# Adaptive-modulation projection on TensorE rewritten with the conditioning vectors as stationary operand, four column-tiled partial sums, transposes back to channel layout and a VectorE reduction

A Trainium2 kernel in raw Bass, reviewed for correctness before it was run.

## The reference

~~~python
import math
import jax, jax.numpy as jnp
from jax import lax
import numpy as np
D_MODEL = 1024
BATCH = 1
SEQ = 128
DEPTH = 4
DEC_BATCH = 1
DEC_SEQ = 128
PAST_LEN = 128
GRID_W = 64
N_MIXERS = 3
N_DN = (DEPTH + 2) // 3
N_SC = (DEPTH + 1) // 3
N_NA = DEPTH // 3
N_DENSE = (DEPTH + 1) // 2
N_MOE = DEPTH // 2
DN_DK = 128
DN_DV = 128
DN_HEADS = D_MODEL // DN_DK
DN_CONV = 3
DN_CHUNK = 64
SC_CONV = 3
NA_HD = 64
NA_HEADS = D_MODEL // NA_HD
WIN_H = 8
WIN_W = 16
NA_QB = WIN_W
NA_KB = 2 * WIN_W
D_FF = 2816
N_EXPERTS = 8
TOP_K = 2
D_FF_EXPERT = 1408
EPS = 1e-6
NEG_INF = -1e30
kernel_name = "hybrid_diffusion_trunk_step"
def rms_norm(x, g):
    x32 = x.astype(jnp.float32)
    y = x32 * lax.rsqrt(jnp.mean(x32 * x32, axis=-1, keepdims=True) + EPS)
    return (y * g.astype(jnp.float32)).astype(x.dtype)
def l2_norm(x):
    x32 = x.astype(jnp.float32)
    return x32 * lax.rsqrt(jnp.sum(x32 * x32, axis=-1, keepdims=True) + EPS)
def modulate(x, g, shift, scale):
    return rms_norm(x, g) * (1 + scale) + shift
def conv_centred(x, w):
    k = w.shape[0]
    t = x.shape[1]
    p = k // 2
    xp = jnp.pad(x, ((0, 0), (p, p), (0, 0)))
    return sum(xp[:, j:j + t] * w[j] for j in range(k))
def chunk_gated_delta(q, k, v, g, beta, s0):
    b, h, t, dk = q.shape
    dv = v.shape[-1]
    c = DN_CHUNK
    n = t // c
    q = q.reshape(b, h, n, c, dk)
    k = k.reshape(b, h, n, c, dk)
    v = v.reshape(b, h, n, c, dv)
    g = jnp.cumsum(g.reshape(b, h, n, c), axis=-1)
    beta = beta.reshape(b, h, n, c)
    incl = jnp.tril(jnp.ones((c, c), dtype=bool))
    strict = jnp.tril(jnp.ones((c, c), dtype=bool), -1)
    diff = g[..., :, None] - g[..., None, :]
    decay = jnp.where(incl, jnp.exp(jnp.where(incl, diff, 0.0)), 0.0)
    kb = k * beta[..., None]
    a = jnp.where(strict, jnp.einsum('bhnid,bhnjd->bhnij', kb, k) * decay, 0.0)
    lower = a + jnp.eye(c, dtype=a.dtype)
    rhs = jnp.concatenate([v * beta[..., None], kb * jnp.exp(g)[..., None]], axis=-1)
    sol = lax.linalg.triangular_solve(lower, rhs, left_side=True, lower=True, unit_diagonal=True)
    u, w = sol[..., :dv], sol[..., dv:]
    qk = jnp.einsum('bhnid,bhnjd->bhnij', q, k) * decay
    def step(s, xs):
        q_c, k_c, u_c, w_c, g_c, qk_c = xs
        v_new = u_c - jnp.einsum('bhck,bhkv->bhcv', w_c, s)
        o_c = (jnp.einsum('bhck,bhkv->bhcv', q_c * jnp.exp(g_c)[..., None], s)
               + jnp.einsum('bhij,bhjv->bhiv', qk_c, v_new))
        g_last = g_c[..., -1:]
        s = (s * jnp.exp(g_last)[..., None]
             + jnp.einsum('bhck,bhcv->bhkv', k_c * jnp.exp(g_last - g_c)[..., None], v_new))
        return s, o_c
    xs = tuple(jnp.moveaxis(z, 2, 0) for z in (q, k, u, w, g, qk))
    s_final, o = lax.scan(step, s0, xs)
    o = jnp.moveaxis(o, 0, 2).reshape(b, h, t, dv)
    return o, s_final
def deltanet_mixer(h, s0, w_in, w_ab, conv_w, a_log, dt_bias, norm_g, w_out):
    b, t, _ = h.shape
    proj = h @ w_in
    qkv = jax.nn.silu(conv_centred(proj[..., :3 * D_MODEL], conv_w))
    z = proj[..., 3 * D_MODEL:]
    q, k, v = jnp.split(qkv, 3, axis=-1)
    def heads(x, d):
        return x.reshape(b, t, DN_HEADS, d).transpose(0, 2, 1, 3).astype(jnp.float32)
    q = l2_norm(heads(q, DN_DK)) * (DN_DK ** -0.5)
    k = l2_norm(heads(k, DN_DK))
    v = heads(v, DN_DV)
    ab = (h @ w_ab).astype(jnp.float32).reshape(b, t, 2, 2, DN_HEADS)
    g = -jnp.exp(a_log.astype(jnp.float32)) * jax.nn.softplus(ab[:, :, :, 0] + dt_bias.astype(jnp.float32))
    beta = jax.nn.sigmoid(ab[:, :, :, 1])
    g = g.transpose(0, 2, 3, 1)
    beta = beta.transpose(0, 2, 3, 1)
    s0 = s0.astype(jnp.float32)
    o_f, s_f = chunk_gated_delta(q, k, v, g[:, 0], beta[:, 0], s0[:, 0])
    def flip(x):
        return jnp.flip(x, axis=2)
    o_b, s_b = chunk_gated_delta(flip(q), flip(k), flip(v), flip(g[:, 1]), flip(beta[:, 1]), s0[:, 1])
    o = (o_f + flip(o_b)).transpose(0, 2, 1, 3)
    o = rms_norm(o, norm_g) * jax.nn.silu(z.reshape(b, t, DN_HEADS, DN_DV).astype(jnp.float32))
    out = o.reshape(b, t, D_MODEL).astype(h.dtype) @ w_out
    return out, jnp.stack([s_f, s_b], axis=1)
def shortconv_mixer(h, w_in, conv_w, w_out):
    bg, cg, u = jnp.split(h @ w_in, 3, axis=-1)
    return (bg * conv_centred(cg * u, conv_w)) @ w_out
def na_project(h, w_qkv, q_norm, k_norm):
    b, t, _ = h.shape
    q, k, v = jnp.split(h @ w_qkv, 3, axis=-1)
    def heads(x):
        return x.reshape(b, t, NA_HEADS, NA_HD).transpose(0, 2, 1, 3)
    return rms_norm(heads(q), q_norm), rms_norm(heads(k), k_norm), heads(v)
def merge_heads(o):
    b, h, t, d = o.shape
    return o.transpose(0, 2, 1, 3).reshape(b, t, h * d)
def na_context(h, w_qkv, q_norm, k_norm, w_out):
    q, k, v = na_project(h, w_qkv, q_norm, k_norm)
    s = jnp.einsum('bhqd,bhkd->bhqk', q, k).astype(jnp.float32) * (NA_HD ** -0.5)
    p = jax.nn.softmax(s, axis=-1).astype(v.dtype)
    o = jnp.einsum('bhqk,bhkd->bhqd', p, v)
    return merge_heads(o).astype(h.dtype) @ w_out, k, v
def na_latent(h, k_ctx, v_ctx, w_qkv, q_norm, k_norm, rpb, w_out):
    b, n, _ = h.shape
    rows = n // GRID_W
    kh = min(WIN_H, rows)
    ncb = GRID_W // NA_QB
    q, k, v = na_project(h, w_qkv, q_norm, k_norm)
    r = jnp.arange(rows)
    key_rows = jnp.clip(r - kh // 2, 0, rows - kh)[:, None] + jnp.arange(kh)
    c0 = jnp.arange(ncb) * NA_QB
    key_cols = jnp.clip(c0 - WIN_W // 2, 0, GRID_W - NA_KB)[:, None] + jnp.arange(NA_KB)
    q_cols = c0[:, None] + jnp.arange(NA_QB)
    col_start = jnp.clip(q_cols - WIN_W // 2, 0, GRID_W - WIN_W)[..., None]
    col_ok = (key_cols[:, None, :] >= col_start) & (key_cols[:, None, :] < col_start + WIN_W)
    mask = jnp.broadcast_to(col_ok[:, :, None, :], (ncb, NA_QB, kh, NA_KB)).reshape(ncb, NA_QB, kh * NA_KB)
    idx = (key_rows[:, None, :, None] * GRID_W + key_cols[None, :, None, :]).reshape(rows, ncb, kh * NA_KB)
    k_blk = jnp.take(k, idx, axis=2)
    v_blk = jnp.take(v, idx, axis=2)
    q_blk = q.reshape(b, NA_HEADS, rows, ncb, NA_QB, NA_HD)
    dr = key_rows - r[:, None] + (WIN_H - 1)
    dc = jnp.clip(key_cols[:, None, :] - q_cols[:, :, None] + (WIN_W - 1), 0, 2 * WIN_W - 2)
    bias = rpb[:, dr[:, None, None, :, None], dc[None, :, :, None, :]]
    bias = bias.reshape(NA_HEADS, rows, ncb, NA_QB, kh * NA_KB).astype(jnp.float32)
    scale = NA_HD ** -0.5
    s_loc = jnp.einsum('bhrcqd,bhrckd->bhrcqk', q_blk, k_blk).astype(jnp.float32) * scale + bias
    s_loc = jnp.where(mask, s_loc, NEG_INF)
    s_ctx = jnp.einsum('bhrcqd,bhld->bhrcql', q_blk, k_ctx).astype(jnp.float32) * scale
    p = jax.nn.softmax(jnp.concatenate([s_loc, s_ctx], axis=-1), axis=-1)
    nloc = kh * NA_KB
    o = (jnp.einsum('bhrcqk,bhrckd->bhrcqd', p[..., :nloc].astype(v.dtype), v_blk)
         + jnp.einsum('bhrcql,bhld->bhrcqd', p[..., nloc:].astype(v_ctx.dtype), v_ctx))
    o = o.reshape(b, NA_HEADS, n, NA_HD)
    return merge_heads(o).astype(h.dtype) @ w_out
def dense_ffn(h, w_gu, w_down):
    g, u = jnp.split(h @ w_gu, 2, axis=-1)
    return (jax.nn.silu(g) * u) @ w_down
def moe_ffn(h, router, w_gu, w_down):
    logits = (h @ router).astype(jnp.float32)
    top_v, top_i = lax.top_k(logits, TOP_K)
    w = jax.nn.softmax(top_v, axis=-1)
    combine = jnp.sum(jax.nn.one_hot(top_i, N_EXPERTS, dtype=jnp.float32) * w[..., None], axis=-2)
    gu = jnp.einsum('btd,edf->btef', h, w_gu)
    g, u = jnp.split(gu, 2, axis=-1)
    act = jax.nn.silu(g) * u * combine[..., None].astype(h.dtype)
    return jnp.einsum('btef,efd->btd', act, w_down)
def setup_inputs(seed: int = 0) -> dict:
    key = jax.random.key(seed)
    ks = iter(jax.random.split(key, 48))
    f32 = jnp.float32
    D = D_MODEL
    def nrm(shape, s):
        return jax.random.normal(next(ks), shape, f32) * s
    def gain(shape):
        return 1.0 + nrm(shape, 0.05)
    x_prompt = nrm((BATCH, SEQ, D), 1.0)
    x_sample = nrm((DEC_BATCH, DEC_SEQ, D), 1.0)
    state_dn = nrm((DEC_BATCH, N_DN, 2, DN_HEADS, DN_DK, DN_DV), 0.1)
    cache_na_k = nrm((DEC_BATCH, N_NA, NA_HEADS, PAST_LEN, NA_HD), 1.0)
    cache_na_v = nrm((DEC_BATCH, N_NA, NA_HEADS, PAST_LEN, NA_HD), 1.0)
    c = nrm((DEC_BATCH, D), 1.0)
    c_ctx = nrm((D,), 1.0)
    ada_w = nrm((DEPTH, D, 6 * D), D ** -0.5)
    ada_b = nrm((DEPTH, 6 * D), 0.02)
    norm_mix = gain((DEPTH, D))
    norm_ffn = gain((DEPTH, D))
    dn_w_in = nrm((N_DN, D, 4 * D), D ** -0.5)
    dn_w_ab = nrm((N_DN, D, 4 * DN_HEADS), D ** -0.5)
    dn_conv = nrm((N_DN, DN_CONV, 3 * D), DN_CONV ** -0.5)
    dn_a_log = jnp.log(jax.random.uniform(next(ks), (N_DN, 2, DN_HEADS), f32, 1.0, 16.0))
    dt = jnp.exp(jax.random.uniform(next(ks), (N_DN, 2, DN_HEADS), f32, math.log(1e-3), math.log(1e-1)))
    dn_dt_bias = dt + jnp.log(-jnp.expm1(-dt))
    dn_norm = gain((N_DN, DN_DV))
    dn_w_out = nrm((N_DN, D, D), D ** -0.5)
    sc_w_in = nrm((N_SC, D, 3 * D), D ** -0.5)
    sc_conv = nrm((N_SC, SC_CONV, D), SC_CONV ** -0.5)
    sc_w_out = nrm((N_SC, D, D), D ** -0.5)
    na_w_qkv = nrm((N_NA, D, 3 * D), D ** -0.5)
    na_q_norm = gain((N_NA, NA_HD))
    na_k_norm = gain((N_NA, NA_HD))
    na_rpb = nrm((N_NA, NA_HEADS, 2 * WIN_H - 1, 2 * WIN_W - 1), 0.1)
    na_w_out = nrm((N_NA, D, D), D ** -0.5)
    ff_w_gu = nrm((N_DENSE, D, 2 * D_FF), D ** -0.5)
    ff_w_down = nrm((N_DENSE, D_FF, D), D_FF ** -0.5)
    moe_router = nrm((N_MOE, D, N_EXPERTS), D ** -0.5)
    moe_w_gu = nrm((N_MOE, N_EXPERTS, D, 2 * D_FF_EXPERT), D ** -0.5)
    moe_w_down = nrm((N_MOE, N_EXPERTS, D_FF_EXPERT, D), D_FF_EXPERT ** -0.5)
    return {
        "x_prompt": x_prompt, "x_sample": x_sample,
        "state_dn": state_dn, "cache_na_k": cache_na_k, "cache_na_v": cache_na_v,
        "c": c, "c_ctx": c_ctx,
        "ada_w": ada_w, "ada_b": ada_b, "norm_mix": norm_mix, "norm_ffn": norm_ffn,
        "dn_w_in": dn_w_in, "dn_w_ab": dn_w_ab, "dn_conv": dn_conv, "dn_a_log": dn_a_log,
        "dn_dt_bias": dn_dt_bias, "dn_norm": dn_norm, "dn_w_out": dn_w_out,
        "sc_w_in": sc_w_in, "sc_conv": sc_conv, "sc_w_out": sc_w_out,
        "na_w_qkv": na_w_qkv, "na_q_norm": na_q_norm, "na_k_norm": na_k_norm,
        "na_rpb": na_rpb, "na_w_out": na_w_out,
        "ff_w_gu": ff_w_gu, "ff_w_down": ff_w_down,
        "moe_router": moe_router, "moe_w_gu": moe_w_gu, "moe_w_down": moe_w_down,
    }
def reference(x_prompt, x_sample, state_dn, cache_na_k, cache_na_v, c, c_ctx,
              ada_w, ada_b, norm_mix, norm_ffn,
              dn_w_in, dn_w_ab, dn_conv, dn_a_log, dn_dt_bias, dn_norm, dn_w_out,
              sc_w_in, sc_conv, sc_w_out,
              na_w_qkv, na_q_norm, na_k_norm, na_rpb, na_w_out,
              ff_w_gu, ff_w_down, moe_router, moe_w_gu, moe_w_down):
    xp = x_prompt
    xs = x_sample
    new_dn, new_k, new_v = [], [], []
    for i in range(DEPTH):
        m_ctx = jnp.split(jax.nn.silu(c_ctx) @ ada_w[i] + ada_b[i], 6, axis=-1)
        m_lat = [z[:, None, :] for z in jnp.split(jax.nn.silu(c) @ ada_w[i] + ada_b[i], 6, axis=-1)]
        hp = modulate(xp, norm_mix[i], m_ctx[0], m_ctx[1])
        hs = modulate(xs, norm_mix[i], m_lat[0], m_lat[1])
        kind = i % N_MIXERS
        j = i // N_MIXERS
        if kind == 0:
            wts = (dn_w_in[j], dn_w_ab[j], dn_conv[j], dn_a_log[j], dn_dt_bias[j], dn_norm[j], dn_w_out[j])
            s_zero = jnp.zeros((xp.shape[0], 2, DN_HEADS, DN_DK, DN_DV), jnp.float32)
            yp, st = deltanet_mixer(hp, s_zero, *wts)
            ys, _ = deltanet_mixer(hs, state_dn[:, j], *wts)
            new_dn.append(st)
        elif kind == 1:
            yp = shortconv_mixer(hp, sc_w_in[j], sc_conv[j], sc_w_out[j])
            ys = shortconv_mixer(hs, sc_w_in[j], sc_conv[j], sc_w_out[j])
        else:
            yp, kc, vc = na_context(hp, na_w_qkv[j], na_q_norm[j], na_k_norm[j], na_w_out[j])
            ys = na_latent(hs, cache_na_k[:, j], cache_na_v[:, j], na_w_qkv[j], na_q_norm[j],
                           na_k_norm[j], na_rpb[j], na_w_out[j])
            new_k.append(kc)
            new_v.append(vc)
        xp = xp + m_ctx[2] * yp
        xs = xs + m_lat[2] * ys
        hp = modulate(xp, norm_ffn[i], m_ctx[3], m_ctx[4])
        hs = modulate(xs, norm_ffn[i], m_lat[3], m_lat[4])
        f = i // 2
        if i % 2 == 0:
            fp = dense_ffn(hp, ff_w_gu[f], ff_w_down[f])
            fs = dense_ffn(hs, ff_w_gu[f], ff_w_down[f])
        else:
            fp = moe_ffn(hp, moe_router[f], moe_w_gu[f], moe_w_down[f])
            fs = moe_ffn(hs, moe_router[f], moe_w_gu[f], moe_w_down[f])
        xp = xp + m_ctx[5] * fp
        xs = xs + m_lat[5] * fs
    return (xp, xs, jnp.stack(new_dn, axis=1), jnp.stack(new_k, axis=1), jnp.stack(new_v, axis=1))
_drawn_inputs = setup_inputs
def setup_inputs(seed=0):
    import zlib
    import numpy as np
    out = dict(_drawn_inputs(seed))
    spreads = {}
    factors = {'na_q_norm': 7.883, 'na_rpb': 8.0}
    for name, (base, spread) in spreads.items():
        noise = np.random.default_rng([zlib.crc32(name.encode()), seed]).standard_normal(out[name].shape)
        drawn = base * np.exp(spread * noise) if base else spread * noise
        out[name] = __import__('jax').numpy.asarray(drawn.astype(out[name].dtype))
    for name, factor in factors.items():
        out[name] = (out[name] * factor).astype(out[name].dtype)
    return out
~~~

## The kernel before

This version passed the check below.

Parts that the change does not touch are left out, as marked.

~~~python
from contextlib import ExitStack
import numpy as np
import concourse.bass as bass
from concourse import mybir
ALU = mybir.AluOpType
ACT = mybir.ActivationFunctionType
AX = mybir.AxisListType
F32 = mybir.dt.float32
P = 128
DM = 1024
KC = DM // P
T = 128
NT = 2 * T
DEPTH = 4
H = 8
NH = 16
HD = 64
DFF, DFE, NE, TOP_K = 2816, 1408, 8, 2
N_PAR = 12 + 8 + 3 + 4 + 2
GRID_W, WIN_H, WIN_W = 64, 8, 16
EPS = 1e-6
NEG = -1e30
SLOTS = 11
SLOT = 3072
SCR = 3
LEV = 6
KIND = ["dn", "sc", "na", "dn"]
C_ID, C_ONE, C_TF, C_TB, C_BLK, C_NAM, C_LEV = 0, 128, 256, 384, 512, 640, 768
C_RK = C_LEV + LEV * 2 * P
NCONST = C_RK + NE * NE
# ... lines 31 to 49 left out
class Plan:
    def __init__(self):
        self.first, self.slot, self.before, self.arrived = [], [], [], []
        self.scratch, self.scratch_before = {}, {}
        holder, landed, ptr, held, k = [None] * SLOTS, [0] * SLOTS, 0, [], 0
        def add(n, dmas):
            nonlocal ptr
            for _ in range(n):
# ... lines 58 to 83 left out
PLAN = Plan()
DN_LAYERS = [l for l in range(DEPTH) if KIND[l] == "dn"]
def trunk(nc, a, outs):
    y_p, y_s, new_dn, new_k, new_v = outs
    with ExitStack() as ctx:
        def sb(name, shape):
            return ctx.enter_context(nc.sbuf_tensor(name, shape, F32))
        def sem(name):
            return ctx.enter_context(nc.semaphore(name))
# ... lines 93 to 102 left out
        work = sb("work", [P, 10240])
        wab = sb("wab", [P, KC, 32])
        rout = sb("rout", [P, KC, NE])
        arow = sb("arow", [P, 32])
        sm = sb("sm", [P, 24, 32])
        ps = ctx.enter_context(nc.psum_tensor("ps", [P, 8, 512], F32))
        rpad = nc.dram_tensor("rpb_rows", (NH * 3, GRID_W * 127), F32, kind="Internal").ap()
        ident = cst[:, C_ID:C_ID + P]
        ones = cst[:, C_ONE:C_ONE + P]
        tri = [cst[:, C_TF:C_TF + P], cst[:, C_TB:C_TB + P]]
        blk64 = cst[:, C_BLK:C_BLK + P]
        def level(l, transposed=False):
            v = cst[:, C_LEV + 2 * l * P:C_LEV + (2 * l + 2) * P].rearrange("p (d n) -> p d n", d=2)
            if transposed:
                return [v[:, 1, :], v[:, 0, :]]
            return [v[:, 0, :], v[:, 1, :]]
        def wk(off, *dims):
            n = int(np.prod(dims))
            assert off + n <= 10240
            v = work[:, off:off + n]
            if len(dims) == 1:
                return v
            names = "abcd"[:len(dims)]
            return v.rearrange("p (%s) -> p %s" % (" ".join(names), " ".join(names)),
                               **dict(zip(names, dims)))
        def scratch(l, off, *dims):
            s0 = PLAN.scratch[l]
            v = ring[:, s0:s0 + SCR, :].rearrange("p s n -> p (s n)")[:, off:off + int(np.prod(dims))]
            assert off + int(np.prod(dims)) <= SCR * SLOT
            if len(dims) == 1:
                return v
            names = "abcd"[:len(dims)]
            return v.rearrange("p (%s) -> p %s" % (" ".join(names), " ".join(names)),
                               **dict(zip(names, dims)))
        mixT = wk(0, KC, NT)
        W1, W2, W3, W4 = 2048, 4096, 6144, 8192
        xtok = wk(0, 2, DM)
        prow = wk(2048, 9, P)
        gate_s = wk(W1, 3, NT)
        act_s = wk(W1 + 768, 3, NT)
        rk = wk(W1 + 1536, 2, 2, NE * NE).rearrange("p a b (e f) -> p a b e f", e=NE)
        comb_b = wk(W2, NE, NT)
        sc_b, sc_c = wk(W1, 2, 2, NT), wk(W1 + 1024, 2, 2, NT)
        sc_cu = wk(W2, 2, 2, 2, 130)
        sc_y = wk(W3, 2, 2, NT)
        qT, kT, zT = wk(W1, KC, NT), wk(W2, KC, NT), wk(W3, KC, NT)
        vtok = wk(W4, H, 2, P)
        ktok = hT[:, 0:4, :].rearrange("p a b -> p (a b)").rearrange("p (h n) -> p h n", h=H)
        na_bias = wk(W3, NH, P)
        na_vtok = wk(W4, 2, DM)
        rpb_sb = wk(W4, 127)
        slot_in = [sem(f"slot_in{i}") for i in range(SLOTS)]
        consts_in, x_in, par_in = sem("consts_in"), sem("x_in"), sem("par_in")
        small_in = sem("small_in")
        s0_in, ctx_in, rpb_in, rpb_rows, bias_in = (sem("s0_in"), sem("ctx_in"), sem("rpb_in"),
                                                    sem("rpb_rows"), sem("bias_in"))
        state_out = [sem("state_out0"), sem("state_out1")]
        kv_out, y_out = sem("kv_out"), sem("y_out")
        unit_done = sem("unit_done")
        p_pro, p_ss, p_gu, p_ab = (sem("p_" + n) for n in ("pro", "ss", "gu", "ab"))
        p_l2, p_vt, p_kt, p_ct, p_rt, p_cb, p_fin = (sem("p_" + n) for n in ("l2", "vt", "kt", "ct", "rt", "cb", "fin"))
        p_kk, p_m, p_mu, p_t, p_ks, p_y, p_z, p_tz, p_o = (
            sem("p_" + n) for n in ("kk", "m", "mu", "t", "ks", "y", "z", "tz", "o"))
        p_s, p_pt, p_av = sem("p_s"), sem("p_pt"), sem("p_av")
        d_chain, d_pro, d_mod, d_x, d_h, d_prod, d_act, d_mix, d_conv, d_l2, d_vt, d_kt, d_ct = (
            sem("d_" + n) for n in ("chain", "pro", "mod", "x", "h", "prod", "act", "mix", "conv", "l2",
                                    "vt", "kt", "ct"))
        d_gate, d_lg, d_comb, d_fin = sem("d_gate"), sem("d_lg"), sem("d_comb"), sem("d_fin")
        d_dec, d_qd, d_m, d_u, d_r0, d_y, d_z, d_v = (
            sem("d_" + n) for n in ("dec", "qd", "m", "u", "r0", "y", "z", "v"))
        d_loc, d_max, d_p, d_pt = (sem("d_" + n) for n in ("loc", "max", "p", "pt"))
        a_chain, a_pro, a_sq, a_rs, a_h, a_pj, a_sl, a_silu, a_l2sq, a_l2r, a_gate = (
            sem("a_" + n) for n in ("chain", "pro", "sq", "rs", "h", "pj", "sl", "silu", "l2sq", "l2r", "gate"))
        a_dec, a_qe, a_t, a_o, a_lg, a_cb = (sem("a_" + n) for n in ("dec", "qe", "t", "o", "lg", "cb"))
        a_cp, a_exp, a_pt, a_mix = (sem("a_" + n) for n in ("cp", "exp", "pt", "mix"))
        o_z = sem("o_z")
        ctx.enter_context(nc.allow_non_contiguous_dma("weight panels and small parameters"))
        IN_UNITS = {"dn": 16, "sc": 12, "na": 12}
        PJ0 = {0: 0, 1: 16, 2: 24, 3: 36}
        SL0 = {0: 0, 3: 12}
        L20 = {0: 0, 2: 12, 3: 20}
        VT0, KT0 = {0: 0, 2: 4, 3: 8}, {0: 0, 2: 2, 3: 4}
        MIX0 = {0: 0, 1: 4, 3: 8}
        SMALL = {0: 48, 1: 64, 3: 112}
        FFN0 = [0, 22, 110, 132]
        FB = [0, 1, 7]
        ROWS = [64, 64, 64, 64, 73, 24, 2, 73, 16]
        def last_in(j):
            return 3 if j >= 3 else {0: 2, 1: 2, 2: 5}[j]
        def nth(hd, k):
            return 2 * (LEV - 1) * (hd // 2) + 2 * k + hd % 2 + 1
        def ps4(b):
            return ps[:, b, :].rearrange("p (c n) -> p c n", c=4)
        def sv(i, *dims):
            n = int(np.prod(dims))
            v = sm[:, i, 0:n]
            if len(dims) == 1:
                return v
            names = "abcd"[:len(dims)]
            return v.rearrange("p (%s) -> p %s" % (" ".join(names), " ".join(names)),
                               **dict(zip(names, dims)))
        DTB, EXPA, U_, BCP, MAX0, AU, EX, LN1, EB, G_, B1, BETA, GC, TG, EG, KD, NEG_EG, BKD = range(18)
        LG, CMB, MX4, GQ = 18, 19, 20, 21
        def AT(l, p): return scratch(l, 2560 * p, 4, P)
        def QD(l, p): return scratch(l, 2560 * p + 512, 4, P)
# ... lines 208 to 227 left out
        def _(sp):
# ... lines 229 to 231 left out
            def slot_free(n):
# ... lines 233 to 235 left out
                if kind == "unit":
                    sp.wait_ge(unit_done, m + 1)
                elif m == 1:
                    sp.wait_ge(a_mix, KC)
# ... lines 240 to 244 left out
            def panel(n, w, n0, width):
                slot_free(n)
                dst = ring[:, PLAN.slot[n], 0:KC * width].rearrange("p (k n) -> p k n", k=KC)
                sp.dma_start(dst, w[:, n0:n0 + width].rearrange("(k p) n -> p k n", p=P)) \
                    .then_inc(slot_in[PLAN.slot[n]], 16)
            def ffn_unit(s, gate, up, down):
                g = ring[:, s, 0:KC * P].rearrange("p (k n) -> p k n", k=KC)
                v = ring[:, s, KC * P:2 * KC * P].rearrange("p (k n) -> p k n", k=KC)
                sp.dma_start(g, gate).then_inc(slot_in[s], 16)
                sp.dma_start(v, up).then_inc(slot_in[s], 16)
                sp.dma_start(ring[:, s, 2 * KC * P:SLOT], down).then_inc(slot_in[s], 16)
            for l in range(DEPTH):
                f = PLAN.first[l]
# ... lines 258 to 286 left out
                with sp.Fori(1, 2 if l % 2 == 0 else NE) as it:
                    for j in range(SLOTS):
                        sp.wait_ge(unit_done, it * SLOTS + (n0 + j - SLOTS + 1))
                        unit(it, j)
            sp.wait_ge(d_fin, 4)
# ... lines 292 to 295 left out
        def _(po):
# ... lines 297 to 308 left out
            for half in range(2):
                for r, nm in enumerate(("na_q_norm", "na_k_norm")):
                    po.dma_start(prow[r:r + 1, 6, half * HD:(half + 1) * HD], a[nm]).then_inc(par_in, 16)
            rows(8, 0, a["c_ctx"].rearrange("(n p) -> n p", p=P))
            rows(8, 8, a["c"][0].rearrange("(n p) -> n p", p=P))
# ... lines 314 to 319 left out
            def dn_states(l):
                i, j = DN_LAYERS.index(l), l // 3
                if PLAN.scratch_before[l] is not None:
                    po.wait_ge(unit_done, PLAN.scratch_before[l] + 1)
                for d in range(2):
                    po.dma_start(S0(l)[:, d], a["state_dn"][0, j, d].rearrange("h k v -> k h v")) \
# ... lines 326 to 343 left out
            for r in range(2):
                for r2 in range(2):
                    src = bass.AP(rpad.tensor, (r2 - r + 1) * GRID_W * 127 + 63,
                                  [[126, GRID_W], [3 * GRID_W * 127, NH], [1, GRID_W]])
                    po.dma_start(na_bias[r * GRID_W:(r + 1) * GRID_W, :, r2 * GRID_W:(r2 + 1) * GRID_W],
                                 src).then_inc(bias_in, 16)
            po.wait_ge(unit_done, PLAN.scratch_before[2] + 1)
            po.dma_start(kctok.rearrange("p (h d) -> p h d", h=NH),
                         a["cache_na_k"][0, 0].rearrange("h l d -> l h d")).then_inc(ctx_in, 16)
            po.dma_start(vctx, a["cache_na_v"][0, 0].rearrange("h l d -> l h d")).then_inc(ctx_in, 16)
            po.wait_ge(d_vt, VT0[2] + 2)
            po.dma_start(new_v[0, 0].rearrange("h t d -> t h d"),
                         na_vtok[:, 0, :].rearrange("p (h d) -> p h d", h=NH)).then_inc(kv_out, 16)
            po.wait_ge(d_kt, KT0[2] + 2)
            po.dma_start(new_k[0, 0].rearrange("h t d -> t h d"),
                         ktok_na.rearrange("p (h d) -> p h d", h=NH)).then_inc(kv_out, 16)
            po.wait_ge(kv_out, 32)
            dn_small(1)
            dn_states(3)
            po.dma_start(rout[:], a["moe_router"][1].rearrange("(k p) n -> p k n", p=P)).then_inc(small_in, 16)
            for out in state_out:
                po.wait_ge(out, 8 * H * len(DN_LAYERS))
        @block.tensor
        def _(pe):
            def mm(out, lhsT, rhs, start=True, stop=True, **kw):
                return pe.matmul(out, lhsT, rhs, start=start, stop=stop, **kw)
            def arrive(n):
                pe.wait_ge(slot_in[PLAN.slot[n]], PLAN.arrived[n])
            pe.wait_ge(consts_in, 16)
            pe.wait_ge(x_in, 32)
            for b in range(4):
                for k in range(2):
                    for g in range(2):
                        c = 2 * b + k
                        ins = pe.transpose(ps[:, 2 + b, (2 * k + g) * P:(2 * k + g + 1) * P],
                                           xtok[:, g, c * P:(c + 1) * P], ident)
                ins.then_inc(p_pro, 1)
            pe.wait_ge(par_in, 16 * N_PAR)
            for k, r in enumerate(ROWS):
                ins = pe.transpose(ps[:, [0, 1, 6][k // 4], (k % 4) * P:(k % 4) * P + r],
                                   prow[0:r, k, :], ident[0:r, 0:r])
            ins.then_inc(p_pro, 1)
            pe.wait_ge(a_pro, 1)
            def ada(l):
                f = PLAN.first[l]["ada"]
                if l > 0:
                    pe.wait_ge(d_mod, l)
                for i in range(16):
                    arrive(f + i)
                    w = ring[:, PLAN.slot[f + i], :].rearrange("p (k n) -> p k n", k=KC)
                    for c in range(3):
                        n = 3 * i + c
                        for k in range(KC):
                            ins = mm(ps[:, 6, 2 * n:2 * n + 2], w[:, k, c * P:(c + 1) * P], csil[:, :, k],
                                     k == 0, k == KC - 1)
                    ins.then_inc(unit_done, 1)
            def norm(s):
                for k in range(KC):
                    if k % 4 == 0:
                        pe.wait_ge(a_sq, 2 * s + k // 4 + 1)
                    ins = mm(ps[:, 7, 0:NT], ones, hT[:, k, :], k == 0, k == KC - 1)
                ins.then_inc(p_ss, 1)
            def project(n, b, rhs, s=None):
                arrive(n)
                w = ring[:, PLAN.slot[n], 0:KC * 256].rearrange("p (k n) -> p k n", k=KC)
                for c in range(2):
                    for k in range(KC):
                        if s is not None and c == 0:
                            pe.wait_ge(d_h, 8 * s + k + 1)
                            pe.wait_ge(a_h, 8 * s + k + 1)
                        ins = mm(ps[:, b, c * NT:(c + 1) * NT], w[:, k, c * P:(c + 1) * P], rhs[:, k, :],
                                 k == 0, k == KC - 1)
                ins.then_inc(unit_done, 1)
            def out_proj(l):
                for i in range(4):
                    if i >= 2:
                        pe.wait_ge(d_x, 8 * l + i - 1)
                    project(PLAN.first[l]["out"] + i, i % 2, mixT)
            def sums(l, w, src_bank, mat):
                pe.wait_ge(a_l2sq, L20[l] + w + 1)
                if w >= 2:
                    pe.wait_ge(a_l2r, L20[l] + w - 1)
                mm(ps[:, src_bank, :], mat, SQ(l, w % 2)).then_inc(p_l2, 1)
            def deltanet(l):
                i = DN_LAYERS.index(l)
                u = PLAN.first[l]["in"]
                for w in range(16):
                    if w >= 2:
                        pe.wait_ge(a_pj, PJ0[l] + w - 1)
                    project(u + w, w % 2, hT, 2 * l if w == 0 else None)
                pe.wait_ge(small_in, SMALL[l])
                for g in range(2):
                    for k in range(KC):
                        mm(ps[:, 6, 32 * g:32 * g + 32], hT[:, k, g * P:(g + 1) * P], wab[:, k, :],
                           k == 0, k == KC - 1)
                mm(ps[:, 6, 64:96], ones[0:1, :], arow[0:1, :]).then_inc(p_ab, 1)
                pe.wait_ge(a_sl, SL0[l] + 12)
                for m in range(4):
# ... lines 442 to 457 left out
                for d in range(2):
                    mm(ps[:, 7, 16 * d:16 * d + 16], tri[d], sv(G_, 32)[:, 16 * d:16 * d + 16])
                mm(ps[:, 7, 32:64], ones, sv(G_, 32)).then_inc(p_ab, 1)
                pe.wait_ge(s0_in, 32 * (i + 1))
                pe.wait_ge(d_kt, KT0[l] + 2)
# ... lines 463 to 647 left out
            def ffn(l):
                n0, c0 = PLAN.first[l]["ffn"], FFN0[l]
                revs = 2 if l % 2 == 0 else NE
                if l % 2 == 1:
                    router(l)
                def gate_up(it, j, first):
                    n = n0 + j
                    pe.wait_ge(slot_in[PLAN.slot[n]], it * 48 + PLAN.arrived[n])
                    if not first or j >= 3:
                        pe.wait_ge(d_act, it * SLOTS + (c0 + j - last_in(j) + 1))
                    w = ring[:, PLAN.slot[n], 0:2 * KC * P].rearrange("p (v k n) -> p v k n", v=2, k=KC)
                    for v in range(2):
                        for k in range(KC):
# ... lines 661 to 663 left out
                            ins = mm(ps[:, FB[j % 3], v * NT:(v + 1) * NT], w[:, v, k, :], hT[:, k, :],
                                     k == 0, k == KC - 1)
                    ins.then_inc(p_gu, 1)
                def down(it, j, start=False, stop=False):
                    pe.wait_ge(d_act, it * SLOTS + (c0 + j + 1))
# ... lines 669 to 671 left out
                    for k in range(KC):
                        ins = mm(ps[:, 2 + k // 2, (k % 2) * NT:(k % 2 + 1) * NT], w[:, k * P:(k + 1) * P],
                                 act_s[:, j % 3, :], start and k % 2 == 0, stop, skip_group_check=True)
                    return ins.then_inc(unit_done, 1)
                gate_up(0, 0, True)
                for j in range(1, SLOTS):
# ... lines 678 to 700 left out
        def _(act):
# ... lines 702 to 708 left out
            def inv_sqrt(out, src, scale):
                link(f(out, src, ACT.Ln, scale=scale, bias=eps[:, 0:1]))
                return f(out, out, ACT.Exp, scale=-0.5)
            act.wait_ge(d_pro, 6)
            f(csil[:].rearrange("p g k -> p (g k)"), par[:, 8, 0:16], ACT.Silu).then_inc(a_pro, 1)
            def norm(s):
                for half in range(2):
                    if s > 0:
                        act.wait_ge(d_x, 4 * s - 2 + 2 * half)
                    else:
                        act.wait_ge(d_pro, 6)
                    f(hT[:, 4 * half:4 * half + 4, :], xT[:, 4 * half:4 * half + 4, :], ACT.Square).then_inc(a_sq, 1)
                act.wait_ge(p_ss, s + 1)
                link(f(rstd[:], ps[:, 7, 0:NT], ACT.Ln, scale=1.0 / DM, bias=eps[:, 0:1]))
                f(rstd[:], rstd[:], ACT.Exp, scale=-0.5).then_inc(a_rs, 1)
                l, m = s // 2, s % 2
                for k in range(KC):
                    act.wait_ge(d_h, 8 * s + k + 1)
                    f(hT[:, k, P:NT], mixT[:, k, P:NT], ACT.Identity, scale=gsc[:, m, k, 1:2],
                      bias=mod[:, 24 * m + k, 1:2]).then_inc(a_h, 1)
            def group(l, w, src, scale):
                f(SQ(l, w % 2), src, ACT.Square).then_inc(a_l2sq, 1)
# ... lines 731 to 745 left out
            def deltanet(l):
# ... lines 747 to 750 left out
                for w in range(17):
                    if w < 16:
                        act.wait_ge(unit_done, u + w + 1)
                        if w < 12:
                            if w >= 2:
# ... lines 756 to 770 left out
                link(f(sv(EX, 32), sv(AU, 32), ACT.Exp, scale=-1.0))
                f(sv(LN1, 32), sv(EX, 32), ACT.Ln, bias=ones[:, 0:1]).then_inc(a_gate, 1)
                act.wait_ge(d_gate, 3 * i + 3)
                f(sv(EG, 32), sv(GC, 32), ACT.Exp)
# ... lines 775 to 801 left out
            def shortconv(l):
                u = PLAN.first[l]["in"]
                for j in range(4):
                    if j >= 2:
                        act.wait_ge(d_mix, MIX0[l] + j - 1)
                    for part, t in ((0, sc_b), (1, sc_c)):
                        act.wait_ge(unit_done, u + 3 * j + part + 1)
                        f(t[:, j % 2].rearrange("p c n -> p (c n)"), ps[:, (3 * j + part) % 2, :],
                          ACT.Copy).then_inc(a_pj, 1)
            def attention(l):
                u = PLAN.first[l]["in"]
                dest = [pair(t, w) for t in (qT, kT, mixT) for w in range(4)]
                for w in range(12):
                    act.wait_ge(unit_done, u + w + 1)
                    f(dest[w], ps[:, w % 2, :], ACT.Copy).then_inc(a_pj, 1)
                groups(l, [pair(qT, w) for w in range(4)] + [pair(kT, w) for w in range(4)], 0, 1.0 / HD,
# ... lines 818 to 846 left out
                    after(j)
            def ffn(l):
                c0, revs = FFN0[l], 2 if l % 2 == 0 else NE
                if l % 2 == 1:
                    i = l // 2
                    act.wait_ge(d_lg, i + 1)
                    f(sv(CMB, 16), sv(CMB, 16), ACT.Exp).then_inc(a_lg, 1)
                    for b in range(4):
                        act.wait_ge(p_cb, 4 * i + b + 1)
                        f(comb_b[:, 2 * b:2 * b + 2, :].rearrange("p e n -> p (e n)"), ps[:, 2 + b, :],
                          ACT.Copy).then_inc(a_cb, 1)
                def unit(it, j, first):
                    act.wait_ge(p_gu, it * SLOTS + (c0 + j + 1))
                    if not first or j >= 3:
                        act.wait_ge(d_act, it * SLOTS + (c0 + j - last_in(j) + 1))
                    f(gate_s[:, j % 3, :], ps[:, FB[j % 3], 0:NT], ACT.Silu).then_inc(a_silu, 1)
                for j in range(SLOTS):
                    unit(0, j, True)
                with act.Fori(1, revs) as it:
                    for j in range(SLOTS):
                        unit(it, j, False)
            for l in range(DEPTH):
                norm(2 * l)
                {"dn": deltanet, "sc": shortconv, "na": attention}[KIND[l]](l)
                norm(2 * l + 1)
                ffn(l)
        @block.vector
        def _(dve):
            chained = [0]
            def link(ins):
                chained[0] += 1
                ins.then_inc(d_chain, 1)
                dve.wait_ge(d_chain, chained[0])
            tt, ts, stt, cp = dve.tensor_tensor, dve.tensor_scalar, dve.scalar_tensor_tensor, dve.tensor_copy
            dve.memset(eps[:], EPS)
            for b in range(4):
                dve.wait_ge(p_pro, b + 1)
                cp(pair(xT, b), ps[:, 2 + b, :]).then_inc(d_pro, 1)
            dve.wait_ge(p_pro, 5)
            dve.wait_ge(consts_in, 16)
            for k, r in enumerate(ROWS):
                ins = cp(par[:, k, 0:r], ps[:, [0, 1, 6][k // 4], (k % 4) * P:(k % 4) * P + r])
            ins.then_inc(d_pro, 1)
            ts(sv(GQ, 2)[:, 0:1], ones[:, 0:1], float(HD) ** -0.5, None, ALU.mult).then_inc(d_pro, 1)
            def modulation(l):
                dve.wait_ge(unit_done, PLAN.first[l]["ada"] + 16)
                dve.wait_ge(d_x, 8 * l)
                if l == 0:
                    dve.wait_ge(d_pro, 6)
                link(tt(mod[:], ps[:, 6, 0:96].rearrange("p (n g) -> p n g", g=2),
                        par[:, l, 0:48, None].to_broadcast([P, 48, 2]), ALU.add))
                for m in range(2):
                    ins = stt(gsc[:, m], mod[:, 24 * m + 8:24 * m + 16, :], 1.0,
                              par[:, l, 48 + 8 * m:56 + 8 * m, None].to_broadcast([P, KC, 2]), ALU.add, ALU.mult)
                ins.then_inc(d_mod, 1)
                dve.wait_ge(d_mod, l + 1)
            def norm(s):
                m = s % 2
                dve.wait_ge(a_rs, s + 1)
                for k in range(KC):
                    link(tt(mixT[:, k, :], xT[:, k, :], rstd[:], ALU.mult))
                    ts(hT[:, k, 0:P], mixT[:, k, 0:P], gsc[:, m, k, 0:1], mod[:, 24 * m + k, 0:1],
                       ALU.mult, ALU.add).then_inc(d_h, 1)
            def residual(b, bank, col):
                for c in range(2):
                    for g in range(2):
                        k = 2 * b + c
                        ins = stt(xT[:, k, g * P:(g + 1) * P], ps[:, bank, c * NT + g * P:c * NT + (g + 1) * P],
                                  mod[:, col + k, g:g + 1], xT[:, k, g * P:(g + 1) * P], ALU.mult, ALU.add)
                ins.then_inc(d_x, 1)
            def out_proj(l):
                for i in range(4):
                    dve.wait_ge(unit_done, PLAN.first[l]["out"] + i + 1)
                    residual(i, i % 2, 16)
            def conv(y, x, w):
                def v(t):
                    return t.rearrange("p (g n) -> p g n", g=2)
                link(ts(v(y), x[:, :, 1:129], w(1), None, ALU.mult))
                link(stt(v(y), x[:, :, 0:128], w(0), v(y), ALU.mult, ALU.add))
                return stt(v(y), x[:, :, 2:130], w(2), v(y), ALU.mult, ALU.add)
            def conv2(ys, xs, ws):
                def v(t):
                    return t.rearrange("p (g n) -> p g n", g=2)
                for tap, first in ((1, True), (0, False), (2, False)):
                    for c in range(2):
                        x = xs[c][:, :, tap:tap + 128]
                        if first:
                            ins = ts(v(ys[c]), x, ws[c](tap), None, ALU.mult)
                        else:
                            ins = stt(v(ys[c]), x, ws[c](tap), v(ys[c]), ALU.mult, ALU.add)
                    if tap != 2:
                        link(ins)
# ... lines 939 to 941 left out
            def deltanet(l):
                i = DN_LAYERS.index(l)
                if PLAN.scratch_before[l] is not None:
                    dve.wait_ge(unit_done, PLAN.scratch_before[l] + 1)
                for b in range(2):
                    dve.memset(CB(l, b)[:, :, :, 0:1], 0.0)
                    ins = dve.memset(CB(l, b)[:, :, :, 129:130], 0.0)
                ins.then_inc(d_conv, 1)
                for w in range(12):
# ... lines 951 to 954 left out
                    conv2([CY(l, b)[:, c, :] for c in range(2)], [CB(l, b)[:, c] for c in range(2)],
                          [lambda tap, n=2 * w + c: par[:, 4 + l, 24 * tap + n:24 * tap + n + 1]
                           for c in range(2)]).then_inc(d_conv, 1)
                dve.wait_ge(p_ab, 2 * i + 1)
                ab = ps[:, 6, 0:64].rearrange("p (g d k h) -> p d g k h", g=2, d=2, k=2)
                link(cp(sv(DTB, 32), ps[:, 6, 64:96]))
                dtb = sv(DTB, 32)[:, 16:32].rearrange("p (d h) -> p d h", d=2)
                link(tt(sv(U_, 2, 2, H), ab[:, :, :, 0, :], dtb[:, :, None, :].to_broadcast([P, 2, 2, H]), ALU.add))
                cp(sv(BCP, 2, 2, H), ab[:, :, :, 1, :])
                ts(sv(MAX0, 32), sv(U_, 32), 0.0, None, ALU.max).then_inc(d_gate, 1)
                dve.wait_ge(rpb_rows, 16)
                for m in range(4):
                    dve.wait_ge(p_vt, VT0[l] + m + 1)
                    cp(vtok[:, 2 * m:2 * m + 2].rearrange("p h g n -> p (h g n)"), ps[:, 4 + m % 2, :]).then_inc(d_vt, 1)
                for w in range(8):
                    t = pair(qT if w < 4 else kT, w % 4)
                    dve.wait_ge(a_l2r, L20[l] + w + 1)
                    stt(t, t, float(P) ** -0.5 if w < 4 else 1.0, RS(l, w % 2), ALU.mult, ALU.mult).then_inc(d_l2, 1)
                dve.wait_ge(a_gate, 2 * i + 1)
                link(tt(sv(B1, 32), sv(MAX0, 32), sv(LN1, 32), ALU.add))
# ... lines 975 to 979 left out
                for m in range(2):
                    dve.wait_ge(p_kt, KT0[l] + m + 1)
                    cp(ktok[:, 4 * m:4 * m + 4].rearrange("p h n -> p (h n)"), ps[:, 4 + m, :]).then_inc(d_kt, 1)
                dve.wait_ge(p_ab, 2 * i + 2)
                link(cp(sv(GC, 32), ps[:, 7, 0:32]))
                tt(sv(TG, 32), ps[:, 7, 32:64], sv(GC, 32), ALU.subtract).then_inc(d_gate, 1)
                dve.wait_ge(a_gate, 2 * i + 2)
                ts(sv(NEG_EG, 32), sv(EG, 32), -1.0, None, ALU.mult)
# ... lines 988 to 1010 left out
                def s_qd(h, p, hd, X, Y, Z):
# ... lines 1012 to 1020 left out
                    link(halves(AT(l, p), level(0, True), MM(l, p), ALU.mult))
                    tt(UU(l, p), ident[:, None, :].to_broadcast([P, 4, P]), MM(l, p), ALU.subtract).then_inc(d_qd, 1)
                def s_m(lev):
                    def f(h, p, hd, X, Y, Z):
# ... lines 1025 to 1027 left out
                def s_u(lev):
                    def f(h, p, hd, X, Y, Z):
                        dve.wait_ge(p_mu, nth(hd, lev - 1))
                        tt(UU(l, p), UU(l, p), ps4(Y), ALU.subtract).then_inc(d_u, 1)
                    return f
                def s_y(h, p, hd, X, Y, Z):
                    dve.wait_ge(p_y, hd + 1)
                    cp(MM(l, p), ps4(X)).then_inc(d_y, 1)
                def s_z(h, p, hd, X, Y, Z):
                    dve.wait_ge(p_z, hd + 1)
                    cp(TT(l, p)[64:128, 0:2, :], ps4(Y)[64:128, 0:2, :])
                    cp(TT(l, p)[0:64, 2:4, :], ps4(Y)[0:64, 2:4, :]).then_inc(d_z, 1)
                def s_v(h, p, hd, X, Y, Z):
                    dve.wait_ge(p_tz, hd + 1)
# ... lines 1042 to 1060 left out
                for m in range(4):
# ... lines 1062 to 1065 left out
                    dve.wait_ge(d_l2, L20[l] + 8 + m + 1)
                    tt(t, t, pair(zT, m), ALU.mult).then_inc(d_mix, 1)
            def shortconv(l):
                u = PLAN.first[l]["in"]
# ... lines 1070 to 1073 left out
                for j in range(4):
                    b = j % 2
                    dve.wait_ge(a_pj, PJ0[l] + 2 * j + 2)
                    dve.wait_ge(unit_done, u + 3 * j + 3)
                    tt(sc_cu[:, b].rearrange("p c g n -> p (c g) n")[:, :, 1:129],
                       sc_c[:, b].rearrange("p c (g n) -> p (c g) n", g=2), ps4((3 * j + 2) % 2),
                       ALU.mult).then_inc(d_prod, 1)
                    dve.wait_ge(d_prod, j + 1)
                    link(conv2([sc_y[:, b, c, :] for c in range(2)], [sc_cu[:, b, c] for c in range(2)],
                               [lambda tap, n=2 * j + c: par[:, 5, 8 * tap + n:8 * tap + n + 1]
                                for c in range(2)]))
                    tt(mixT[:, 2 * j:2 * j + 2, :], sc_y[:, b], sc_b[:, b], ALU.mult).then_inc(d_mix, 1)
            def attention(l):
                dve.wait_ge(bias_in, 64)
                link(tt(na_bias, na_bias, cst[:, None, C_NAM:C_NAM + P].to_broadcast([P, NH, P]), ALU.add))
                for m in range(2):
                    dve.wait_ge(p_ct, m + 1)
                    cp(kctxT[:, 4 * m:4 * m + 4, :].rearrange("p c n -> p (c n)"), ps[:, 6 + m, :]).then_inc(d_ct, 1)
                for m in range(4):
                    dve.wait_ge(p_vt, VT0[l] + m + 1)
                    cp(na_vtok[:, m // 2, 512 * (m % 2):512 * (m % 2) + 512], ps[:, 4 + m % 2, :]).then_inc(d_vt, 1)
                link(ts(sv(GQ, 2)[:, 1:2], par[:, 6, 0:1], sv(GQ, 2)[:, 0:1], None, ALU.mult))
                for w in range(8):
# ... lines 1097 to 1100 left out
                for m in range(2):
                    dve.wait_ge(p_kt, KT0[l] + m + 1)
                    cp(ktok_na[:, 512 * m:512 * m + 512], ps[:, 4 + m, :]).then_inc(d_kt, 1)
                def local(j):
                    p = j % 2
# ... lines 1106 to 1113 left out
                    link(dve.tensor_reduce(mx[:, 2:4], SS(p)[:, :, 2 * P:3 * P], AX.X, ALU.max))
                    ts(mx, mx, -1.0, None, ALU.mult).then_inc(d_max, 1)
                def weigh(j):
                    p = j % 2
# ... lines 1118 to 1126 left out
                for j in range(KC):
# ... lines 1128 to 1130 left out
                    dve.wait_ge(p_pt, j + 1)
                    cp(PT(j % 2)[:, 1, :], ps[:, 5, 0:384]).then_inc(d_pt, 1)
            def routing(l):
                i = l // 2
# ... lines 1135 to 1150 left out
                link(ts(rank, rank, float(TOP_K), None, ALU.is_lt))
                tt(e, lg, mx[:, 0:2, None].to_broadcast([P, 2, NE]), ALU.subtract).then_inc(d_lg, 1)
                dve.wait_ge(a_lg, i + 1)
                link(tt(sv(CMB, 16), sv(CMB, 16), rank, ALU.mult))
                link(dve.tensor_reduce(mx[:, 2:4], e, AX.X, ALU.add))
                link(dve.reciprocal(mx[:, 2:4], mx[:, 2:4]))
                tt(e, e, mx[:, 2:4, None].to_broadcast([P, 2, NE]), ALU.mult).then_inc(d_comb, 1)
                dve.wait_ge(a_cb, 4 * (i + 1))
            def ffn(l):
                c0, revs, moe = FFN0[l], 2 if l % 2 == 0 else NE, l % 2 == 1
                if moe:
                    routing(l)
                    m0 = 4 + (0 if l == 1 else SLOTS * NE)
                def unit(it, j, first):
                    dve.wait_ge(a_silu, it * SLOTS + (c0 + j + 1))
                    if not first or j >= 3:
                        dve.wait_ge(unit_done, it * SLOTS + (PLAN.first[l]["ffn"] + j - last_in(j) + 1))
                    ins = tt(act_s[:, j % 3, :], gate_s[:, j % 3, :], ps[:, FB[j % 3], NT:2 * NT], ALU.mult)
                    if moe:
# ... lines 1170 to 1176 left out
                with dve.Fori(1, revs) as it:
                    for j in range(SLOTS):
                        unit(it, j, False)
                dve.wait_ge(unit_done, PLAN.first[l]["ffn"] + SLOTS * revs)
                for b in range(4):
                    residual(b, 2 + b, 40)
# ... lines 1183 to 1189 left out
            for m in range(4):
                dve.wait_ge(p_fin, m + 1)
                cp(xtok[:, m // 2, 512 * (m % 2):512 * (m % 2) + 512], ps[:, [0, 1, 6, 7][m], :]).then_inc(d_fin, 1)
_INS = ["x_prompt", "x_sample", "state_dn", "cache_na_k", "cache_na_v", "c", "c_ctx", "ada_w", "ada_b",
        "norm_mix", "norm_ffn", "dn_w_in", "dn_w_ab", "dn_conv", "dn_a_log", "dn_dt_bias", "dn_norm",
        "dn_w_out", "sc_w_in", "sc_conv", "sc_w_out", "na_w_qkv", "na_q_norm", "na_k_norm", "na_rpb",
        "na_w_out", "ff_w_gu", "ff_w_down", "moe_router", "moe_w_gu", "moe_w_down"]
_OUTS = [(1, T, DM), (1, T, DM), (1, 2, 2, H, P, P), (1, 1, NH, T, HD), (1, 1, NH, T, HD)]
def kernel(**inputs):
# ... lines 1199 to 1202 left out
    for name in _INS + ["consts"]:
        x = shape_constants() if name == "consts" else np.ascontiguousarray(inputs[name])
        arrays[f"in_{name}"] = x
        args[name] = nc.dram_tensor(f"in_{name}", x.shape, mybir.dt.from_np(x.dtype), kind="ExternalInput").ap()
    outs = [nc.dram_tensor(f"out_{i}", shape, F32, kind="ExternalOutput").ap() for i, shape in enumerate(_OUTS)]
# ... lines 1208 to 1211 left out
~~~

## The change

The modulation projection used to stream only two columns per matmul, with a full 128-column weight load for each. The new form makes the two conditioning vectors the stationary operand and streams each 384-wide weight panel. The eight contraction chunks are split over four 32-partition column tiles, so that neighbouring matmuls fall in different parts of the array. VectorE copies each panel's partial rows to SBUF, TensorE transposes them back to channel-major layout, and one reduction sums the four partials into `mod`. Banks 0/1, banks 6/7 and the two halves of `ada_rows` are double-buffered so that the stages overlap.

~~~diff
--- before.py
+++ after.py
@@ -141,8 +141,9 @@
         gate_s = wk(W1, 3, NT)
         act_s = wk(W1 + 768, 3, NT)
         rk = wk(W1 + 1536, 2, 2, NE * NE).rearrange("p a b (e f) -> p a b e f", e=NE)
         comb_b = wk(W2, NE, NT)
+        ada_rows = wk(W2, 2, 384)
         sc_b, sc_c = wk(W1, 2, 2, NT), wk(W1 + 1024, 2, 2, NT)
         sc_cu = wk(W2, 2, 2, 2, 130)
         sc_y = wk(W3, 2, 2, NT)
         qT, kT, zT = wk(W1, KC, NT), wk(W2, KC, NT), wk(W3, KC, NT)
@@ -158,9 +159,10 @@
                                                     sem("rpb_rows"), sem("bias_in"))
         state_out = [sem("state_out0"), sem("state_out1")]
         kv_out, y_out = sem("kv_out"), sem("y_out")
         unit_done = sem("unit_done")
-        p_pro, p_ss, p_gu, p_ab = (sem("p_" + n) for n in ("pro", "ss", "gu", "ab"))
+        p_pro, p_ss, p_gu, p_ab, p_at = (sem("p_" + n) for n in ("pro", "ss", "gu", "ab", "at"))
+        d_ae, d_ar = sem("d_ae"), sem("d_ar")
         p_l2, p_vt, p_kt, p_ct, p_rt, p_cb, p_fin = (sem("p_" + n) for n in ("l2", "vt", "kt", "ct", "rt", "cb", "fin"))
         p_kk, p_m, p_mu, p_t, p_ks, p_y, p_z, p_tz, p_o = (
             sem("p_" + n) for n in ("kk", "m", "mu", "t", "ks", "y", "z", "tz", "o"))
         p_s, p_pt, p_av = sem("p_s"), sem("p_pt"), sem("p_av")
@@ -385,19 +387,30 @@
             ins.then_inc(p_pro, 1)
             pe.wait_ge(a_pro, 1)
             def ada(l):
                 f = PLAN.first[l]["ada"]
-                if l > 0:
-                    pe.wait_ge(d_mod, l)
-                for i in range(16):
-                    arrive(f + i)
-                    w = ring[:, PLAN.slot[f + i], :].rearrange("p (k n) -> p k n", k=KC)
-                    for c in range(3):
-                        n = 3 * i + c
-                        for k in range(KC):
-                            ins = mm(ps[:, 6, 2 * n:2 * n + 2], w[:, k, c * P:(c + 1) * P], csil[:, :, k],
-                                     k == 0, k == KC - 1)
-                    ins.then_inc(unit_done, 1)
+                pe.wait_ge(d_mod, l)
+                for i in range(17):
+                    if i < 16:
+                        arrive(f + i)
+                        if i >= 2:
+                            pe.wait_ge(d_ae, 16 * l + i - 1)
+                        w = ring[:, PLAN.slot[f + i], :].rearrange("p (k n) -> p k n", k=KC)
+                        for m in range(2):
+                            for j in range(4):
+                                k = 2 * j + m
+                                ins = mm(ps[32 * j:32 * j + 2, i % 2, 0:384], csil[:, :, k], w[:, k, :],
+                                         m == 0, m == 1)
+                        ins.then_inc(unit_done, 1)
+                    if i >= 1:
+                        t = i - 1
+                        pe.wait_ge(d_ae, 16 * l + t + 1)
+                        if t >= 2:
+                            pe.wait_ge(d_ar, 16 * l + t - 1)
+                        for c in range(3):
+                            ins = pe.transpose(ps[:, 6 + t % 2, c * P:(c + 1) * P],
+                                               ada_rows[:, t % 2, c * P:(c + 1) * P], ident)
+                        ins.then_inc(p_at, 1)
             def norm(s):
                 for k in range(KC):
                     if k % 4 == 0:
                         pe.wait_ge(a_sq, 2 * s + k // 4 + 1)
@@ -885,16 +898,29 @@
             dve.wait_ge(p_pro, 5)
             dve.wait_ge(consts_in, 16)
             for k, r in enumerate(ROWS):
                 ins = cp(par[:, k, 0:r], ps[:, [0, 1, 6][k // 4], (k % 4) * P:(k % 4) * P + r])
-            ins.then_inc(d_pro, 1)
-            ts(sv(GQ, 2)[:, 0:1], ones[:, 0:1], float(HD) ** -0.5, None, ALU.mult).then_inc(d_pro, 1)
+            link(ins)
+            link(dve.memset(ps[:, 0:2, 0:384], 0.0))
+            ts(sv(GQ, 2)[:, 0:1], ones[:, 0:1], float(HD) ** -0.5, None, ALU.mult).then_inc(d_pro, 2)
             def modulation(l):
-                dve.wait_ge(unit_done, PLAN.first[l]["ada"] + 16)
                 dve.wait_ge(d_x, 8 * l)
+                for i in range(17):
+                    if i < 16:
+                        dve.wait_ge(unit_done, PLAN.first[l]["ada"] + i + 1)
+                        if i >= 2:
+                            dve.wait_ge(p_at, 16 * l + i - 1)
+                        cp(ada_rows[:, i % 2, :], ps[:, i % 2, 0:384]).then_inc(d_ae, 1)
+                    if i >= 1:
+                        t = i - 1
+                        dve.wait_ge(p_at, 16 * l + t + 1)
+                        part = ps[:, 6 + t % 2, 0:384].rearrange("p (c j m) -> p c m j", c=3, j=4)
+                        dve.tensor_reduce(mod[:, 3 * t:3 * t + 3, :], part[:, :, 0:2, :], AX.X, ALU.add) \
+                            .then_inc(d_ar, 1)
+                dve.wait_ge(d_ar, 16 * (l + 1))
                 if l == 0:
                     dve.wait_ge(d_pro, 6)
-                link(tt(mod[:], ps[:, 6, 0:96].rearrange("p (n g) -> p n g", g=2),
+                link(tt(mod[:], mod[:],
                         par[:, l, 0:48, None].to_broadcast([P, 48, 2]), ALU.add))
                 for m in range(2):
                     ins = stt(gsc[:, m], mod[:, 24 * m + 8:24 * m + 16, :], 1.0,
                               par[:, l, 48 + 8 * m:56 + 8 * m, None].to_broadcast([P, KC, 2]), ALU.add, ALU.mult)
~~~

## The check

The check is the build for the chip, then a run in the instruction-level simulator with its race detector on. The run must end, and the outputs must be finite and agree with the reference within bounds. The ways it can end:

A. it passes
B. a data race: two accesses to the same memory (SBUF, PSUM or DRAM) that nothing orders, a PSUM bank conflict among them
C. a semaphore race: a wait that different increments can meet, or an increment or clear that is not ordered with a wait and can change what the wait sees
D. deadlock or hang: instructions wait on each other for ever, whether the build finds the cycle, the simulator stops, or the run times out
E. NaN or inf turns up in an output or on the way
F. wrong values: finite, but they differ from the reference by more than the check allows
G. a read of memory that was never written or still holds another tile's data, or an access out of bounds
H. the build refuses the kernel: no space, an operand or instruction that the hardware rules do not allow, or a check of the builder such as low-precision accumulation
I. the chip stops the program with an error

## The review, before the run

**Arithmetic and layout.** Row 32j+g of bank `i % 2` holds the sum over k=2j and 2j+1 for vector g. After the transpose that row is column 32j+g. The view `"p (c j m) -> p c m j"` has m=32, so `part[:, :, 0:2, :]` is [P,3,2,4]. Reducing X sums the four partials into `mod[:, 3*t:3*t+3, :]`. This is correct and matches the old n=3i+c.

**PSUM written-bits.** Four groups are open at once in one bank, each in its own quadrant. The Trainium skill (PSUM page) makes the zero region bank × quadrant, so each m=1 matmul accumulates. The remaining doubt is whether interleaved groups are accepted without `skip_group_check`, and an output starting at partition 96.

**Uninitialised reads.** The copy takes all 128 partitions of banks 0/1, columns 0:384. At layer 0 the new memset covers them. `link(ins)` orders the memset after the `par` copies, and `d_pro` 6, then `a_pro`, orders it before the matmuls. Later layers find finite gate/up leftovers, whose transposed columns are never read. `d_pro` still reaches 4+2=6.

**Pipeline counts.**
- Unit i waits `d_ae` ≥ 16l+i-1, which is copy i-2. Safe.
- Transpose t waits `d_ae` ≥ 16l+t+1 and `d_ar` ≥ 16l+t-1. These are copy t and reduce t-2. Safe.
- Copy i waits `p_at` ≥ 16l+i-1, so its `ada_rows` half is free. Safe.
- No cycle: each wait points at an earlier half-trip of the other engine.

**`ada_rows` at W2.** It aliases `comb_b`, `kT` and `sc_cu`. VectorE starts writing after `d_x` ≥ 8l, when `comb_b` is finished. The later W2 users follow VectorE's last `p_at` wait. Safe.

**Entry to ada(l).** Banks 0, 1 and 7 were last used by gate/up. Each `down` waits `d_act`, so their readers have finished. Safe.

**Exit from ada(l).** This place deserves the least trust. The last trip has t=15, so the transposes go to bank 6 + 15 % 2 = 7. VectorE then waits `p_at` ≥ 16l+16 and reduces `ps[:, 7, 0:384]`.

PE has no further wait in `ada` after that `p_at` increment. Its last `d_ar` wait is 16l+14, which is reduce 13. Next in the natural layer order is `norm(2*l)`, which writes `mm(ps[:, 7, 0:NT], ones, hT[:, k, :], ...)`, columns 0:256 of the same bank.

That norm waits only for `a_sq`. ScalarE raises it after `d_pro` 6 at layer 0, or after `d_x` 8l-2 and 8l later. Neither depends on reduce 15, and `a_sq` has normally arrived long before. So PE can overwrite columns 0:256 of bank 7 while VectorE is still reading mod chunks 45 to 47. It is both a same-bytes race and a bank × quadrant conflict.

The old code kept modulation in bank 6 and needed no wait here. The `d_mod` ≥ l wait at the start of `ada(l)` covers only the previous layer's modulation. If the omitted PE loop ran norm before ada instead, transpose t=1 would overwrite bank 7 against ScalarE's `Ln` read of it, also unordered. Only a hidden PE wait between ada and norm would save it, and the visible waits suggest none. The cure would be a PE wait on `d_ar` ≥ 16(l+1) before norm's first matmul.

**Numerics.** fp32 throughout; only the summation order changes.

Chances: A 6%, B 79%, C 1%, D 1%, E 1%, F 3%, G 1%, H 7%, I 1%.

Forecast: B

## The result

The version failed with a data race.

~~~text
PsumBankConflict: PSUM bank conflict (core 0): DVE READ(ps) and the earlier PE WRITE(ps) both use PSUM bank 7, partitions 0-31, and nothing orders them: the earlier instruction is PE instruction #209 and engine DVE is only synchronized with PE instructions through #201. Two engines may not access one 2048-byte PSUM bank within the same 32-partition quadrant at the same time, reads included and whether or not their bytes overlap (here partitions 0-127 on PE and 0-127 on DVE): the bank is one single-ported RAM per partition and the hardware does not arbitrate. On trn2 the NEFF runs to completion and NRT reports TRAINIUM_NC_ERROR_TYPE_PSUM_COLLISION (NRT_EXEC_COMPLETED_WITH_ERR, code 1004), a colliding read can return corrupted data and a colliding Activation or DVE write is mostly dropped; measured for every pairing of a PE write, an Activation read or write and a DVE read or write in one block, clean across quadrants and across banks. Order the two with a semaphore wait, or put them on different banks. (neuron-cc's scheduler fences such pairs, in a pass concourse does not run; Tile serializes the accesses to each PSUM bank.)
Prior Instruction I-1423 :  PE Matmult out=[dt.float32@ps_set+3584:[[4096, 128], [1, 256]]] in=[dt.float32@hT_set+1792:[[2048, 128], [1, 256]], dt.float32@cst_set+128:[[2368, 128], [1, 128]]] start_tensor_calc=False stop_tensor_calc=True tile_size=(128, 128) tile_position=(0, 0)  update:S[p_ss]++1
Current Instruction I-9873 : DVE TensorReduce wait:S[p_at]>=16 out=[dt.float32@mod_set+90:[[96, 128], [1, 6]]] in=[dt.float32@ps_set+3584:[[4096, 128], [128, 3], [1, 2], [32, 4]]] op=AluOpType.add axis=AxisListType.X  update:S[d_ar]++1
~~~

## The repair

A later version passed the same check. Against the failing version:

~~~diff
--- before.py
+++ after.py
@@ -405,18 +405,19 @@
                         t = i - 1
                         pe.wait_ge(d_ae, 16 * l + t + 1)
                         if t >= 2:
                             pe.wait_ge(d_ar, 16 * l + t - 1)
                         for c in range(3):
                             ins = pe.transpose(ps[:, 6 + t % 2, c * P:(c + 1) * P],
                                                ada_rows[:, t % 2, c * P:(c + 1) * P], ident)
                         ins.then_inc(p_at, 1)
             def norm(s):
+                pe.wait_ge(d_ar, 16 * (s // 2 + 1))
                 for k in range(KC):
                     if k % 4 == 0:
                         pe.wait_ge(a_sq, 2 * s + k // 4 + 1)
                     ins = mm(ps[:, 7, 0:NT], ones, hT[:, k, :], k == 0, k == KC - 1)
                 ins.then_inc(p_ss, 1)
             def project(n, b, rhs, s=None):
                 arrive(n)
                 w = ring[:, PLAN.slot[n], 0:KC * 256].rearrange("p (k n) -> p k n", k=KC)
                 for c in range(2):
~~~

## Why

**The fault.** The new `ada(l)` alternates its transposes between banks 6 and 7 through `ps[:, 6 + t % 2, c * P:(c + 1) * P]`. The last trip is t=15, so it lands in bank 7. VectorE reads that bank in `dve.tensor_reduce(mod[:, 3 * t:3 * t + 3, :], ...)`.

After its last `ins.then_inc(p_at, 1)`, TensorE leaves `ada` without waiting for that read. At t=15 its latest wait was `pe.wait_ge(d_ar, 16 * l + t - 1)`. At layer 0 that is 14, which covers the reductions t=0 to 13.

TensorE then runs `norm(0)`, which writes `ps[:, 7, 0:NT]` in the same bank. Its only wait is on `a_sq`. ScalarE raises `a_sq` for s=0 after `d_pro` 6, which a VectorE instruction ahead of `modulation(0)` raises. Nothing in that chain depends on reduction 15.

**How the message arises.** The reader's output is `mod_set+90`. One row of `mod` is 48 × 2 values and 3·15·2 = 90, so this is t=15. Its input `ps_set+3584` is 7·512, which is bank 7, and it waits for `p_at` ≥ 16, which makes it layer 0.

The writer reads `hT_set+1792`, which is 7·256, so it is k=7, the last matmul of `norm(0)`. It updates `p_ss`.

The instruction numbers agree:

- The prologue has 16 transposes of `xtok` and 9 of `prow`.
- The first `ada` has 16·8 = 128 matmuls and 16·3 = 48 transposes.
- The total is 201, exactly the point through which VectorE is synchronized. The eight norm matmuls are #202 to #209.

So `norm` follows `ada` directly in TensorE's stream, and the reduction is ordered after the transposes but not against the norm.

Columns 0:256 hold chunks 45 and 46. These are FFN gate chunks, since `residual(b, 2 + b, 40)` starts at column 40. Chunk 47 shares only the bank.

The old code kept modulation in bank 6 and the norm sum in bank 7. The next TensorE work in `deltanet`, `project`, waits for `d_h`, which VectorE raises only after modulation. The missing wait did no harm until modulation began to use bank 7.

**The repair.** The whole repair is one line at the head of `norm(s)`: `pe.wait_ge(d_ar, 16 * (s // 2 + 1))`. Each layer raises `d_ar` 16 times, so for s=2l the wait is met only when reduction 15 of layer l has completed.

This cures the fault. The norm's write to bank 7 is now ordered after the read, which removes both the bank conflict and the overwriting of live bytes. For s=2l+1 the wait is already met and adds no ordering.

It adds no cycle. Reduction 15 and the VectorE work ahead of it need from TensorE only matmuls and transposes issued before the wait. The repaired version passed the same check.

The rest of the new path is unchanged by the repair and passed with it: the column-tiled partial sums, the memset of banks 0 and 1, `ada_rows` in W2, and the `d_ae` and `p_at` waits.

**Not settled.** The run stopped at the conflict, so it does not show whether `mod` held wrong values. The visible waits give layers 1 to 3 the same gap, since `a_sq` there hangs on `d_x` 8l-2 and 8l. No run above shows a conflict in those layers. Moving the last transposes to another bank might also have worked; not run.

## On a chip

Yes, it could do harm on a chip. The Trainium skill (PSUM page) and the tool message both say that the hardware does not arbitrate a TensorE write against a VectorE read in one bank and quadrant: the run ends with status 1004 and the read can return wrong data. Even without a same-cycle collision, the norm could replace the partial sums of chunks 45 and 46 before they are read; this follows from the code, and no chip run is shown.

## The review in hindsight

The review named the fault, the letter and the cure. The deciding step was to follow TensorE past the end of `ada(l)` and compare its last wait with its next write: "Its last `d_ar` wait is 16l+14, which is reduce 13." It then traced `a_sq` back to `d_pro` 6 and `d_x`, and showed that neither depends on reduction 15. The tool's pair is the one it described: the t=15 reduction on bank 7 against the norm's matmuls.

Its proposed cure, "a PE wait on `d_ar` ≥ 16(l+1) before norm's first matmul", has the effect of the line that was added.

One detail can be made finer. VectorE does read "mod chunks 45 to 47", as it says, but the overwritten columns 0:256 hold only chunks 45 and 46; chunk 47 sits in columns 256:384 and shares the bank, not the bytes. The forecast does not depend on this.

## What to carry to other kernels

When a stage becomes double-buffered over PSUM banks, check the exit as well as the steady state. With two buffers the producer's last reuse wait covers only the consumer two trips back, so that wait does not order the final reads against what the producer does next.

For each bank newly brought into use, find the next instruction on every engine that touches it and name the wait that orders the two. Do this by bank and quadrant rather than by column, since the Trainium skill (PSUM page) counts disjoint columns of one bank as a collision too.
